# A change to a kernel

A Trainium2 kernel in Tile. Each change is traced through the code before it is run; then its result is given, and at the end why.

## The inputs

From the reference program:

~~~python
D_MODEL = 1024
BATCH = 1
SEQ = 1024
DEPTH = 2
CTX_LEN = 256
GRID_W = 64
EPS = 1e-6
NEG_INF = -1e30
GLA_HEADS = 6
GLA_DK = 32
GLA_DV = 64
GLA_LOWRANK = 16
GLA_TAU = 16.0
GLA_CHUNK = 16
ROPE_BASE = 10000.0
SC_WIDTH = 256
SC_GROUPS = 4
NA_HEADS = 6
NA_DH = 64
NA_WIN_ROWS = 8
NA_WIN_COLS = 16
FFN_DIM = 2816
GLA_QK = GLA_HEADS * GLA_DK
GLA_V = GLA_HEADS * GLA_DV
NA_W = NA_HEADS * NA_DH
MIX_WIDTH = GLA_V + SC_WIDTH + NA_W
IN_SPLIT = (GLA_QK, GLA_QK, GLA_V, GLA_LOWRANK, GLA_LOWRANK, GLA_V,
            SC_WIDTH, SC_WIDTH, SC_WIDTH, NA_W, NA_W, NA_W)
IN_WIDTH = 2 * GLA_QK + 2 * GLA_V + 2 * GLA_LOWRANK + 3 * SC_WIDTH + 3 * NA_W
kernel_name = "hybrid_gla_shortconv_natten_dit"
_drawn_inputs = setup_inputs
def setup_inputs(seed: int = 0) -> dict:
    key = jax.random.key(seed)
    ks = jax.random.split(key, 24)
    nrm = lambda k, shape, s: jax.random.normal(k, shape, jnp.float32) * s
    return {
        "x": nrm(ks[0], (BATCH, SEQ, D_MODEL), 1.0),
        "c": nrm(ks[1], (BATCH, D_MODEL), 1.0),
        "ctx": nrm(ks[2], (BATCH, CTX_LEN, D_MODEL), 1.0),
        "c_ctx": nrm(ks[3], (D_MODEL,), 1.0),
        "w_ada": nrm(ks[4], (DEPTH, D_MODEL, 6 * D_MODEL), 0.5 * D_MODEL ** -0.5),
        "b_ada": nrm(ks[5], (DEPTH, 6 * D_MODEL), 0.02),
        "norm_mix_g": 1.0 + nrm(ks[6], (DEPTH, D_MODEL), 0.05),
        "norm_ffn_g": 1.0 + nrm(ks[7], (DEPTH, D_MODEL), 0.05),
        "w_in": nrm(ks[8], (DEPTH, D_MODEL, IN_WIDTH), D_MODEL ** -0.5),
        "gla_wg2_fw": nrm(ks[9], (DEPTH, GLA_LOWRANK, GLA_QK), GLA_LOWRANK ** -0.5),
        "gla_bg_fw": nrm(ks[10], (DEPTH, GLA_QK), 0.02),
        "gla_wg2_bw": nrm(ks[11], (DEPTH, GLA_LOWRANK, GLA_QK), GLA_LOWRANK ** -0.5),
        "gla_bg_bw": nrm(ks[12], (DEPTH, GLA_QK), 0.02),
        "gla_norm_g": 1.0 + nrm(ks[13], (DEPTH, GLA_DV), 0.05),
        "sc_conv_w": nrm(ks[14], (DEPTH, 3, SC_WIDTH), 3 ** -0.5),
        "sc_conv_b": nrm(ks[15], (DEPTH, SC_WIDTH), 0.02),
        "na_rpb": nrm(ks[16], (DEPTH, NA_HEADS, 2 * NA_WIN_ROWS - 1, 2 * NA_WIN_COLS - 1), 0.02),
        "w_out": nrm(ks[17], (DEPTH, MIX_WIDTH, D_MODEL), MIX_WIDTH ** -0.5),
        "ffn_w_up": nrm(ks[18], (DEPTH, D_MODEL, 2 * FFN_DIM), D_MODEL ** -0.5),
        "ffn_conv_w": nrm(ks[19], (DEPTH, 3, 2 * FFN_DIM), 3 ** -0.5),
        "ffn_conv_b": nrm(ks[20], (DEPTH, 2 * FFN_DIM), 0.02),
        "ffn_w_down": nrm(ks[21], (DEPTH, FFN_DIM, D_MODEL), FFN_DIM ** -0.5),
        "final_norm_g": 1.0 + nrm(ks[22], (D_MODEL,), 0.05),
    }
def setup_inputs(seed=0):
    import zlib
    import numpy as np
    out = dict(_drawn_inputs(seed))
    spreads = {}
    factors = {'gla_wg2_fw': 2.91,
     'gla_bg_fw': 8.0,
     'gla_wg2_bw': 2.886,
     'gla_bg_bw': 8.0,
     'gla_norm_g': 6.475,
     'sc_conv_b': 8.0,
     'na_rpb': 64.0,
     'ffn_conv_b': 6.868,
     'norm_ffn_g': 2.9}
    for name, (base, spread) in spreads.items():
        noise = np.random.default_rng([zlib.crc32(name.encode()), seed]).standard_normal(out[name].shape)
        drawn = base * np.exp(spread * noise) if base else spread * noise
        out[name] = __import__('jax').numpy.asarray(drawn.astype(out[name].dtype))
    for name, factor in factors.items():
        out[name] = (out[name] * factor).astype(out[name].dtype)
    return out
~~~

## The kernel

This version passes the check below. Parts that the changes do not touch are left out, as marked.

~~~python
from contextlib import ExitStack
import numpy as np
import concourse.bass as bass
import concourse.tile as tile
from concourse import mybir
F32 = mybir.dt.float32
F32R = mybir.dt.float32r
U32 = mybir.dt.uint32
AF = mybir.ActivationFunctionType
ALU = mybir.AluOpType
P = 128
D = 1024
# ... lines 13 to 15 left out
T = NCTX + NLAT
NT = T // P
# ... lines 18 to 28 left out
L0, L1 = slice(NCTX, NCTX + HN), slice(NCTX + HN, T)
# ... lines 30 to 37 left out
PB_GNG = PB_BG + 3
PB_GFIN = PB_GNG + 1
NP_COLS = PB_GFIN + 8
# ... lines 41 to 50 left out
SB = 256
# ... lines 52 to 54 left out
def kernel_body(ctx, tc, A, n_layers=2):
    nc = tc.nc
    V, S, G, PE, SY = nc.vector, nc.scalar, nc.gpsimd, nc.tensor, nc.sync
    PSUM = bass.MemoryType.PSUM
    DRAM = bass.MemoryType.DRAM
# ... lines 60 to 64 left out
    pD = ctx.enter_context(tc.tile_pool(name="pD", bufs=1, space=DRAM))
    PS = {}
    def open_pool(name, side, bufs=1):
        return tc.alloc_tile_pool(name=name, bufs=bufs, side=side, reuse_waits="tile")
    def open_psum(**kinds):
        for key, bufs in kinds.items():
# ... lines 71 to 75 left out
    def bank(n=512):
        return PS["s"].tile([P, 512], F32, tag="s", name="sb_")[:, :n]
    def dbank():
        return PS["d"].tile([P, 512], F32, tag="d", name="db_")
    def const(name, shape, dt=F32):
        t = pc.tile(shape, dt, tag="c_" + name, name="c_" + name)
        SY.dma_start(out=t, in_=A[name])
# ... lines 83 to 88 left out
    prm = [const(f"prm{l}", [P, NP_COLS]) for l in range(n_layers)]
    nbg = [pc.tile([P, 3], F32, tag=f"nbg{l}", name=f"nbg{l}") for l in range(n_layers)]
    for l in range(n_layers):
        V.tensor_scalar(out=nbg[l], in0=prm[l][:, PB_BG:PB_BG + 3], scalar1=-1.0, scalar2=None, op0=ALU.mult)
    eps_t = pc.tile([P, 1], F32, tag="eps", name="eps")
    V.memset(eps_t, EPS)
    mod = [pc.tile([P, 48, 2], F32, tag=f"mod{l}", name=f"mod{l}") for l in range(n_layers)]
    am = [[pc.tile([P, 8, 2], F32, tag=f"am{l}_{i}", name=f"am{l}_{i}") for i in range(2)]
          for l in range(n_layers)]
    gf = pc.tile([P, 8], F32, tag="gf", name="gf")
    V.tensor_scalar(out=gf, in0=prm[n_layers - 1][:, PB_GFIN:PB_GFIN + 8], scalar1=-0.5, scalar2=None,
                    op0=ALU.mult)
# ... lines 101 to 108 left out
    def wunit(src, n=1024, pool=None):
        st = pW.tile([P, n], F32, tag="wst", name="wst", bufs=2)
        SY.dma_start(out=st, in_=src)
# ... lines 112 to 115 left out
        with tc.high_priority():
            S.activation(out=hi, in_=st, func=AF.Copy)
            V.tensor_tensor(out=lo, in0=st, in1=hi.bitcast(F32), op=ALU.subtract)
        return hi, lo
    def mm3(ps, whi, wlo, hhi, hlo, first, last):
        PE.matmul(ps, whi, hhi, start=first, stop=False)
        PE.matmul(ps, whi, hlo, start=False, stop=False)
        PE.matmul(ps, wlo, hhi, start=False, stop=last)
    cT = pc.tile([P, 46], F32, tag="cT", name="cT")
    SY.dma_start(out=cT, in_=A["cT"])
# ... lines 126 to 128 left out
    def ada_steps(l, j0, nj, bufs=2):
        gw = nj * 32
        acc, st = [], {}
        def load(k):
            st[k] = ada_pool[0].tile([P, 4 * gw], F32, tag="ada_w", name="ada_w", bufs=bufs)
            SY.dma_start(out=st[k], in_=A["w_ada"][l, k * P:(k + 1) * P, j0 * P:(j0 + nj) * P])
        def step(k):
# ... lines 136 to 141 left out
            ps = dbank() if "d" in PS else bank()
            for g in range(4):
                PE.matmul(ps[32 * g:32 * g + 32, :gw], cT[:, 2 * k:2 * k + 32], st[k][:, g * gw:(g + 1) * gw],
# ... lines 145 to 149 left out
            if k == KD - 1:
                pt = dbank() if "d" in PS else bank()
                for s in range(nj // 4):
                    PE.transpose(pt[:, s * P:(s + 1) * P], acc[0][:, s * P:(s + 1) * P], ident)
# ... lines 154 to 161 left out
    def ada_chain(l, j0s, nj):
        gw = nj * 32
        todo, st, acc = [(j0, k) for j0 in j0s for k in range(KD)], {}, {}
        def load(i):
            j0, k = todo[i]
            st[i] = ada_pool[0].tile([P, 4 * gw], F32, tag="ada_w", name="ada_w")
            SY.dma_start(out=st[i], in_=A["w_ada"][l, k * P:(k + 1) * P, j0 * P:(j0 + nj) * P])
        def step(i):
            j0, k = todo[i]
            ps = bank()
            for g in range(4):
                PE.matmul(ps[32 * g:32 * g + 32, :gw], cT[:, 2 * k:2 * k + 32], st[i][:, g * gw:(g + 1) * gw],
# ... lines 174 to 181 left out
            if k == KD - 1:
                pt = bank()
                for s in range(nj // 4):
                    PE.transpose(pt[:, s * P:(s + 1) * P], acc[j0][:, s * P:(s + 1) * P], ident)
# ... lines 186 to 197 left out
    def ada_scale(l, i, k0=0, k1=KD):
        jt = 8 if i == 0 else 32
        gp = PB_GMIX if i == 0 else PB_GFFN
        a = am[l][i][:, k0:k1]
        V.tensor_scalar(out=a, in0=mod[l][:, jt + k0:jt + k1, :], scalar1=1.0, scalar2=-0.5,
                        op0=ALU.add, op1=ALU.mult)
        V.tensor_tensor(out=a, in0=a, in1=prm[l][:, gp + k0:gp + k1][:, :, None].to_broadcast([P, k1 - k0, 2]),
                        op=ALU.mult)
    def rstd(pool, tb, after_ffn, nsq=2, nw=2):
        t0, n = tb
# ... lines 208 to 211 left out
        else:
            ms = dbank() if "d" in PS else bank()
        for e in range(2):
# ... lines 215 to 223 left out
            PE.matmul(ms[:, :n], ones, acc[:, :n], start=(e == 0), stop=(e == 1))
        y = pool.tile([P, 512], F32, tag="n_acc0", name="n_y")
        w = pool.tile([P, 512], F32, tag="n_acc1" if nw == 2 else "n_w", name="n_w", bufs=nw)
        S.activation(out=y[:, :n], in_=ms[:, :n], func=AF.Ln, bias=eps_t[:, 0:1])
        S.activation(out=y[:, :n], in_=y[:, :n], func=AF.Exp, scale=-0.5)
        S.activation(out=w[:, :n], in_=y[:, :n], func=AF.Square)
        V.scalar_tensor_tensor(out=w[:, :n], in0=ms[:, :n], scalar=EPS, in1=w[:, :n],
                               op0=ALU.add, op1=ALU.mult)
        V.scalar_tensor_tensor(out=w[:, :n], in0=w[:, :n], scalar=-3.0, in1=y[:, :n],
                               op0=ALU.add, op1=ALU.mult)
# ... lines 234 to 237 left out
            return
        pinned[0] = last_silu[0]
        with tc.issue_after(last_silu[0].ins):
            S.preload_act_table_set("natural_log_exp_and_others")
    def scaled(out, k, t0, n, g, w):
        V.scalar_tensor_tensor(out=out, in0=X[k][:, t0:t0 + n], scalar=g, in1=w[:, :n],
                               op0=ALU.mult, op1=ALU.mult)
    def modulated(pool, l, i, tb, w):
        t0, n = tb
        v = 1 if t0 == 0 else 0
        for k in range(KD):
            hh, hl = H[k]
            if pool is None:
                t = X[k][:, t0:t0 + n]
            elif k % 2 == 0:
                t2 = pool[k // 2 % 2].tile([P, T], F32, tag="f_v", name="n_t")
                t = t2[:, 0:512]
            else:
                t = t2[:, 512:NLAT]
            scaled(t[:, :n], k, t0, n, am[l][i][:, k, v:v + 1], w)
            sh = mod[l][:, (0 if i == 0 else 24) + k, v:v + 1]
            S.activation(out=hh[:, t0:t0 + n], in_=t[:, :n], func=AF.Identity, bias=sh)
            V.scalar_tensor_tensor(out=hl[:, t0:t0 + n], in0=t[:, :n], scalar=sh,
                                   in1=hh[:, t0:t0 + n].bitcast(F32), op0=ALU.add, op1=ALU.subtract)
    def in_proj_steps(l, ct, tbs, evac):
        whi, wlo = wunit(A["win"][l, ct])
        for tb in tbs:
            run_background(1)
            t0, n = tb
            ps = dbank()
            for k in range(KD):
                mm3(ps[:, :n], whi[:, k * P:(k + 1) * P], wlo[:, k * P:(k + 1) * P],
                    H[k][0][:, t0:t0 + n], H[k][1][:, t0:t0 + n], k == 0, k == KD - 1)
                if k < KD - 1:
                    yield n
            with tc.high_priority():
                evac(ps, t0, n)
            yield n
    def norm_in(pool, stats, l, tiles):
        pin_exp_ln()
        for k in range(KD):
            halloc(k)
        ws = [wunit(A["win"][l, ct]) for ct, _ in tiles]
        first = [None]
        def products(i, t0, n):
            (whi, wlo), evac = ws[i], tiles[i][1]
            ps = dbank()
            for k in range(KD):
                mm3(ps[:, :n], whi[:, k * P:(k + 1) * P], wlo[:, k * P:(k + 1) * P],
                    H[k][0][:, t0:t0 + n], H[k][1][:, t0:t0 + n], k == 0, k == KD - 1)
            with tc.high_priority():
                evac(ps, t0, n)
        for b, tb in enumerate(TB_NEXT):
            if b == 0:
                with tc.high_priority():
                    w = rstd(stats, tb, True)
            modulated(pool, l, 0, tb, w)
            for i in range(len(tiles)):
                if tb[0] > 0:
                    products(i, *tb)
                if i == 0 and b + 1 < len(TB_NEXT):
                    w = rstd(stats, TB_NEXT[b + 1], True)
    def in_proj(l, ct, tbs, evac):
        for _ in in_proj_steps(l, ct, tbs, evac):
            pass
    dense = []
    fn = [0]
    def fill(cols):
        while dense and (cols is None or cols > 0):
            try:
                n = next(dense[0])
                cols = None if cols is None else cols - n
            except StopIteration:
# ... lines 311 to 318 stand in the diff
        for name, src, shape, dt in (("wg", f"wg{l}", [P, 3, P], F32),
                                     ("smask", "smask", [P, TG[0][1]], F32), ("zmask", "zmask", [P, 4, 32], F32)):
            cst[name] = pA.tile(shape, dt, tag="gc_" + name, name="gc_" + name)
            SY.dma_start(out=cst[name], in_=A[src])
        vtok = pA.tile([P, NT, 384], F32, tag="vtok", name="vtok")
        cosT = pA.tile([P, NLAT], F32, tag="g_D0", name="g_cos")
        sinT = pA.tile([P, NLAT], F32, tag="g_St", name="g_sin")
        SY.dma_start(out=cosT, in_=A["cos"])
        SY.dma_start(out=sinT, in_=A["sin"])
        for i, ct in enumerate(T_QK):
            def ev_qk(ps, t0, n, i=i):
                raw = pB.tile([P, 512], F32, tag="p_raw", name="p_raw", bufs=2)
                S.activation(out=raw[:, :n], in_=ps[:, :n], func=AF.Copy, scale=qs1[:, i:i + 1])
                if t0 >= NCTX:
                    c0 = t0 - NCTX
                    sh = pB.tile([P, 512], F32R, tag="p_lo", name="p_lo", bufs=2).bitcast(F32)
                    V.stream_shuffle(sh[:, :n], raw[:, :n], [j ^ 1 for j in range(32)])
                    V.tensor_tensor(out=raw[:, :n], in0=raw[:, :n], in1=cosT[:, c0:c0 + n], op=ALU.mult)
# ... lines 337 to 342 stand in the diff
        ps = dbank()
        for k in range(KD):
            for i in range(2):
                for g, (t0, n) in enumerate(TG):
                    PE.matmul(ps[32 * g:32 * g + 32, :n], w[:, 32 * k:32 * k + 32],
                              H[k][i][:, t0:t0 + n].bitcast(F32),
                              start=(k == 0 and i == 0), stop=(k == KD - 1 and i == 1))
        for g, (t0, n) in enumerate(TG):
            S.activation(out=glr[32 * g:32 * g + 32, :n], in_=ps[32 * g:32 * g + 32, :n], func=AF.Copy)
        for i, ct in enumerate(T_V):
            def ev_v(ps, t0, n, i=i):
                raw = pB.tile([P, 512], F32, tag="p_raw", name="p_raw", bufs=2)
                S.activation(out=raw[:, :n], in_=ps[:, :n], func=AF.Copy)
                pt = bank()
                for s in range(n // P):
                    PE.transpose(pt[:, s * P:(s + 1) * P], raw[:, s * P:(s + 1) * P], ident)
# ... lines 359 to 373 stand in the diff
            S.activation(out=raw[:, :n], in_=ps[:, :n], func=AF.Copy)
            SY.dma_start(out=rd[l][p, :, t0:t0 + n], in_=raw[:, :n])
        return T_R[p], ev_r
    def log_sigmoid(pool, src, n, bias, tag):
        a = pool.tile([P, TG[0][1]], F32, tag=tag + "a", name=tag + "a")[:, :n]
        m = pool.tile([P, TG[0][1]], F32, tag=tag + "m", name=tag + "m")[:, :n]
        if bias is None:
            S.activation(out=a[:, :n], in_=src, func=AF.Abs)
            S.activation(out=m[:, :n], in_=src, func=AF.Relu, scale=-1.0)
        else:
            S.activation(out=a[:, :n], in_=src, func=AF.Abs, bias=bias[0])
            S.activation(out=m[:, :n], in_=src, func=AF.Relu, scale=-1.0, bias=bias[1])
# ... lines 386 to 397 stand in the diff
        bg = (prm[l][:, PB_BG + p:PB_BG + p + 1], nbg[l][:, p:p + 1])
        for g, (t0, n) in enumerate(TG):
            r = slice(32 * g, 32 * g + 32)
            fill(FZ)
            z = bank(n)
            PE.matmul(z, wgt[r, p, :], glr[r, :n], start=True, stop=True)
            m, a = log_sigmoid(pA, z, n, bg, "g_y")
            V.tensor_tensor(out=m[:, :n], in0=m[:, :n], in1=a[:, :n], op=ALU.add)
            V.tensor_tensor_scan(Pc[0:64, t0:t0 + n], smask[0:64, :n], m[0:64, :n], 0.0, ALU.mult, ALU.add)
            V.tensor_tensor_scan(Pc[64:128, t0:t0 + n][:, ::-1], smask[64:128, :n][:, ::-1],
                                 m[64:128, :n][:, ::-1], 0.0, ALU.mult, ALU.add)
        P3 = Pc.rearrange("p (t c) -> p t c", c=P)
        Rf = pA.tile([P, NT, 4], F32, tag="g_Rf", name="g_Rf")
        V.tensor_copy(out=Rf[0:64, :, 1:4], in_=P3[0:64, :, 31:127:32])
        V.tensor_copy(out=Rf[0:64, :, 0:1], in_=P3[0:64, :, 127:128])
        V.tensor_copy(out=Rf[64:128, :, 1:4], in_=P3[64:128, :, 32:128:32])
        V.tensor_copy(out=Rf[64:128, :, 0:1], in_=P3[64:128, :, 0:1])
        Ds = pA.tile([P, NT], F32, tag="g_Ds", name="g_Ds")
        V.memset(Ds[:, 0:1], 0.0)
        S.activation(out=Ds[0:64, 1:NT], in_=Rf[0:64, 0:NT - 1, 0], func=AF.Exp, scale=IT)
        S.activation(out=Ds[64:128, 1:3], in_=Rf[64:128, 0:2, 0][:, ::-1], func=AF.Exp, scale=IT)
        S.activation(out=Ds[64:128, 3:NT], in_=Rf[64:128, 3:NT, 0][:, ::-1], func=AF.Exp, scale=IT)
        D0 = pA.tile([P, P, NT], F32, tag="g_D0", name="g_D0")
        S.activation(out=D0, in_=Ds[:, None, :].to_broadcast([P, P, NT]), func=AF.Copy)
        qt, qr = QROWS[p]
        kt, kr = KROWS[p]
        def load2(tag, tile_i, row, t0, n):
            t = w256(tag, 2)
            for h in range(2):
                SY.dma_start(out=t[64 * h:64 * h + 64, :n], in_=qkd[l][tile_i, row:row + 64, t0:t0 + n])
            return t
        for t0 in range(0, T, SB):
            n, ti, nt = SB, t0 // P, SB // P
            kk = load2("g_k", kt, kr, t0, n)
            e = w256("g_e0", 2)
            G.tensor_tensor(out=e.rearrange("p (t c) -> p t c", c=P),
                            in0=Rf[:, ti:ti + nt, 0:1].to_broadcast([P, nt, P]),
                            in1=P3[:, ti:ti + nt, :], op=ALU.subtract)
            S.activation(out=e, in_=e, func=AF.Exp, scale=IT)
            V.tensor_tensor(out=e, in0=e, in1=kk, op=ALU.mult)
            fill(FS)
            pt = bank(n)
            for s in range(nt):
                PE.transpose(pt[:, s * P:(s + 1) * P], e[:, s * P:(s + 1) * P], ident)
            ket = w256("g_ket", 2)
            S.activation(out=ket, in_=pt, func=AF.Copy)
            fill(FS)
            u = bank(n)
            for s in range(nt):
                PE.matmul(u[:, s * P:(s + 1) * P], ket[:, s * P:(s + 1) * P],
                          vtok[:, ti + s, p * P:(p + 1) * P], start=True, stop=True)
            u3 = u.rearrange("p (t c) -> p c t", c=P)
            nf = min(nt, NT - 1 - ti)
            lo = 3 if ti == 2 else ti
            nb = ti + nt - lo
            s_hi = (2 if ti < 2 else 12) - lo
            for h in range(2):
                rf, rb = slice(32 * h, 32 * h + 32), slice(64 + 32 * h, 96 + 32 * h)
                c = slice(64 * h, 64 * h + 64)
                S.activation(out=St[rf, c, ti + 1:ti + 1 + nf], in_=u3[rf, c, 0:nf], func=AF.Copy)
                S.activation(out=St[rb, c, s_hi - nb + 1:s_hi + 1], in_=u3[rb, c, lo - ti:lo - ti + nb][:, :, ::-1],
                             func=AF.Copy)
        Sf = St.rearrange("p c s -> p (c s)")
        V.tensor_tensor_scan(Sf, D0.rearrange("p c s -> p (c s)"), Sf, 0.0, ALU.mult, ALU.add)
        for t0 in range(tbs[0][0], T, SB):
            n, ti, nt = SB, t0 // P, SB // P
            def r3(t, c=P):
# ... lines 465 to 470 stand in the diff
            for j in range(nt):
                sb = (1 if ti < 2 else 11) - ti - j
                G.tensor_copy(out=sw[64:128, j * P:(j + 1) * P], in_=St[64:128, :, sb])
            e0 = w256("g_e0", 2)
            P32 = Pb.rearrange("p (t c) -> p t c", c=32)
            G.tensor_tensor(out=r3(e0, 32), in0=P32, in1=P32[:, :, 15:16].to_broadcast([P, 4 * nt, 32]),
                            op=ALU.subtract)
            g0 = w256("g_g0")
            S.activation(out=g0, in_=e0, func=AF.Exp, scale=IT)
            S.activation(out=e0, in_=e0, func=AF.Exp, scale=-IT)
            k0 = w256("g_k0")
            V.tensor_tensor(out=k0, in0=e0, in1=kk, op=ALU.mult)
# ... lines 483 to 522 stand in the diff
                    PE.matmul(z4[cs, s], k0[:, s * P + 32 * c:s * P + 32 * c + 32], zq0[:, s, :, cs],
                              start=True, stop=True)
# ... lines 525 to 543 stand in the diff
            fill(FO)
            op = bank(n)
            for s in range(nt):
                oc = slice(s * P, (s + 1) * P)
                PE.matmul(op[:, oc], sw[:, oc], qd[:, oc], start=(s == 0), stop=False, skip_group_check=True)
            for s in range(nt):
                oc = slice(s * P, (s + 1) * P)
                for h in range(2):
                    PE.matmul(op[64 * h:64 * h + 64, oc], vtok[:, ti + s, p * P + 64 * h:p * P + 64 * h + 64],
                              at[:, s, h, :], start=False, stop=True, skip_group_check=True)
            o_ = w256("g_o")
            S.activation(out=o_, in_=op, func=AF.Copy)
            sq = w256("g_sq")
            S.activation(out=sq, in_=op, func=AF.Square)
            fill(FO)
            ms = bank(n)
            PE.matmul(ms, bones, sq, start=True, stop=True)
            rt = w256("g_r", 2)
            SY.dma_start(out=rt, in_=rd[l][p, :, t0:t0 + n])
            m, a = log_sigmoid(pA, rt, n, None, "g_y")
            ex = w256("g_sq")
            S.activation(out=ex, in_=ms, func=AF.Ln, bias=eps_t[:, 0:1])
            V.scalar_tensor_tensor(out=ex, in0=ex, scalar=0.5, in1=a, op0=ALU.mult, op1=ALU.add)
            V.tensor_tensor(out=ex, in0=m, in1=ex, op=ALU.add)
            S.activation(out=ex, in_=ex, func=AF.Exp, scale=-1.0)
            V.scalar_tensor_tensor(out=o_, in0=o_, scalar=prm[l][:, PB_GNG:PB_GNG + 1], in1=rt,
                                   op0=ALU.mult, op1=ALU.mult)
            G.tensor_tensor(out=o_, in0=o_, in1=ex, op=ALU.mult)
            SY.dma_start(out=mixd[l][p, :, t0:t0 + n], in_=o_)
    def segs(tbs):
        return ((0, NCTX), (NCTX, NLAT)) if tbs[0][0] == 0 else ((NCTX, NLAT),)
    def conv_taps(v, src, w, tbs, off=0):
        for s0, n in segs(tbs):
            a = s0 + off
            V.scalar_tensor_tensor(out=v[:, s0 + 1:s0 + n], in0=src[:, a:a + n - 1], scalar=w[:, 0:1],
                                   in1=v[:, s0 + 1:s0 + n], op0=ALU.mult, op1=ALU.add)
            V.scalar_tensor_tensor(out=v[:, s0:s0 + n - 1], in0=src[:, a + 1:a + n], scalar=w[:, 2:3],
                                   in1=v[:, s0:s0 + n - 1], op0=ALU.mult, op1=ALU.add)
    def short_conv(l, j, pB, tbs, scv):
        cx = pB.tile([P, T], F32, tag="s_cx", name="s_cx")
        cv = pB.tile([P, T], F32, tag="s_cv", name="s_cv", bufs=2)
        scv.append(cv)
        w = prm[l][:, PB_SCW + 3 * j:PB_SCW + 3 * j + 3]
        bi = prm[l][:, PB_SCB + j:PB_SCB + j + 1]
        def ev_c(ps, t0, n):
            S.activation(out=cx[:, t0:t0 + n], in_=ps[:, :n], func=AF.Copy)
        def ev_x(ps, t0, n):
            V.tensor_tensor(out=cx[:, t0:t0 + n], in0=ps[:, :n], in1=cx[:, t0:t0 + n], op=ALU.mult)
            S.activation(out=cv[:, t0:t0 + n], in_=cx[:, t0:t0 + n], func=AF.Identity, scale=w[:, 1:2], bias=bi)
        def ev_b(ps, t0, n):
            V.tensor_tensor(out=cv[:, t0:t0 + n], in0=ps[:, :n], in1=cv[:, t0:t0 + n], op=ALU.mult)
        yield from in_proj_steps(l, T_SC + 3 * j, tbs, ev_c)
        yield from in_proj_steps(l, T_SC + 3 * j + 1, tbs, ev_x)
        conv_taps(cv, cx, w, tbs)
        yield from in_proj_steps(l, T_SC + 3 * j + 2, tbs, ev_b)
    nq = [pD.tile([3, 64, 2, 2, T], F32, tag=f"nq{l}", name=f"nq{l}") for l in range(n_layers)]
    nk = [pD.tile([2, 3, P, T], F32, tag=f"nk{l}", name=f"nk{l}") for l in range(n_layers)]
    nvd = [pD.tile([3, P, T], F32, tag=f"nvd{l}", name=f"nvd{l}") for l in range(n_layers)]
    def na_proj(l, p, pB):
        last = l == n_layers - 1
        def put(j, ps, t0, n):
            hi = pB.tile([P, 512], F32R, tag="p_hi", name="p_hi", bufs=2)
            lo = pB.tile([P, 512], F32R, tag="p_lo", name="p_lo", bufs=2)
            src, oh, ol = ps[:, :n], hi[:, :n], lo[:, :n]
            if j == 0 and t0 > 0:
                src = src.rearrange("p (r b c) -> p b r c", b=4, r=8)
                oh, ol = (o.rearrange("p (b r c) -> p b r c", b=4, r=8) for o in (oh, ol))
            if j == 0:
                S.activation(out=oh, in_=src, func=AF.Copy, scale=0.125)
                for b in range(4) if t0 > 0 else (slice(None),):
                    o, i, h = ((ol[:, b], src[:, b], oh[:, b]) if t0 > 0 else (ol, src, oh))
                    V.scalar_tensor_tensor(out=o, in0=i, scalar=0.125, in1=h.bitcast(F32),
                                           op0=ALU.mult, op1=ALU.subtract)
            else:
                S.activation(out=oh, in_=src, func=AF.Copy)
                V.tensor_tensor(out=ol, in0=src, in1=oh.bitcast(F32), op=ALU.subtract)
            for part, t in ((0, hi), (1, lo)):
                if j == 0:
                    for h in range(2):
                        SY.dma_start(out=nq[l][p, :, part, h, t0:t0 + n], in_=t[64 * h:64 * h + 64, :n].bitcast(F32))
                else:
                    SY.dma_start(out=nk[l][part, p, :, t0:t0 + n], in_=t[:, :n].bitcast(F32))
# ... lines 626 to 629 left out
        def ev_v(ps, t0, n):
            raw = pB.tile([P, 512], F32, tag="p_raw", name="p_raw", bufs=2)
            V.tensor_copy(out=raw[:, :n], in_=ps[:, :n])
            SY.dma_start(out=nvd[l][p, :, t0:t0 + n], in_=raw[:, :n])
# ... lines 634 to 636 left out
    def na_scores(out3, h, qb, ks, kview):
        PE.matmul(out3, qb[:, 0, h], kview(ks[h]), start=True, stop=False)
        PE.matmul(out3, qb[:, 1, h], kview(ks[h]), start=False, stop=True)
    def na_queries(l, p, pA, c0):
        qb = pA.tile([P, 2, 2, P], F32R, tag="a_q", name="a_q", bufs=4)
        for i in range(2):
            SY.dma_start(out=qb[64 * i:64 * i + 64].rearrange("r a h t -> r (a h) t").bitcast(F32),
                         in_=nq[l][p].rearrange("r a h t -> r (a h) t")[:, :, c0:c0 + P])
        return qb
    def na_softmax(pA, qb, ks, win):
# ... lines 647 to 650 left out
        sc = bank()
# ... lines 652 to 656 left out
        if win is not None:
# ... lines 658 to 660 left out
            for h in range(2):
                sl = bank(nl)
                na_scores(sl.rearrange("p (r c) -> p r c", c=w), h, qb, ks,
                          lambda t: t[:, NCTX:].rearrange("p (r c) -> p r c", c=GW)[:, r0:r0 + NROW, c0:c0 + w])
                V.tensor_tensor_reduce(out=bt[:, h], in0=sl, in1=bt[:, h], scale=1.0, scalar=-3e38,
                                       op0=ALU.add, op1=ALU.max, accum_out=m1[:, h:h + 1])
        context(1)
        if win is not None:
            V.scalar_tensor_tensor(out=nm, in0=m1, scalar=-1.0, in1=nm, op0=ALU.mult, op1=ALU.min)
        for h in range(2):
            S.activation(out=pcx[:, h * NCTX:(h + 1) * NCTX], in_=sc[:, h * NCTX:(h + 1) * NCTX], func=AF.Exp,
                         bias=nm[:, h:h + 1], accum_out=sm[:, h:h + 1])
        if win is not None:
            for h in range(2):
                S.activation(out=bt[:, h], in_=bt[:, h], func=AF.Exp, bias=nm[:, h:h + 1],
                             accum_out=sm[:, 2 + h:3 + h])
            V.tensor_tensor(out=sm[:, 0:2], in0=sm[:, 0:2], in1=sm[:, 2:4], op=ALU.add)
        V.reciprocal(out=sm[:, 0:2], in_=sm[:, 0:2])
        dg = pA.tile([P, 2, P], F32, tag="a_dg", name="a_dg", bufs=2)
        for h in range(2):
            G.tensor_scalar(out=dg[:, h], in0=ident, scalar1=sm[:, h:h + 1], scalar2=float(D), op0=ALU.mult, op1=ALU.mult)
        return pcx, dg
    def na_values(pA, pcx, dg, win, vt, vtc, o, rb):
        chunks = [[], []]
        if win is not None:
            bt, r0, c0, w = win
            w4 = 4 * w
            for h in range(2):
                b = bank()
                for i in range(3):
                    PE.transpose(b[:w4, i * P:(i + 1) * P], bt[:, h, i * w4:(i + 1) * w4], ident)
                pl = pA.tile([P, 3 * P], F32, tag=f"a_pl{h}", name=f"a_pl{h}")
                if h == 0:
                    S.activation(out=pl[:w4], in_=b[:w4, :3 * P], func=AF.Copy)
# ... lines 695 to 697 left out
        b = bank()
        for i in range(4):
            PE.transpose(b[:, i * P:(i + 1) * P], pcx[:, i * P:(i + 1) * P], ident)
        pc_ = pA.tile([P, 512], F32, tag="a_pc", name="a_pc")
        S.activation(out=pc_, in_=b, func=AF.Copy)
# ... lines 703 to 706 left out
        for h in range(2):
            PE.matmul(rb[64 * h:64 * h + 64, :], ones[:, 0:64], dg[:, h], start=True, stop=True)
        nch = len(chunks[0])
        for i in range(nch):
            for h in range(2):
                PE.matmul(o[64 * h:64 * h + 64, :], *chunks[h][i], start=(i == 0), stop=(i == nch - 1))
    def na_pair(l, p, pA, na0):
        last = l == n_layers - 1
        ks = []
        for h in range(2):
            t = pA.tile([P, T], F32R, tag="a_k", name="a_k", bufs=2)
            for i in range(2):
                SY.dma_start(out=t[64 * i:64 * i + 64].bitcast(F32), in_=nk[l][i, p, 64 * h:64 * h + 64])
            ks.append(t)
        vc = pA.tile([P, 16 * 32], F32, tag="a_vw", name="a_vw")[:, :NCTX]
        SY.dma_start(out=vc, in_=nvd[l][p, :, 0:NCTX])
        vtc = pA.tile([P, 2, P], F32, tag="a_vtc", name="a_vtc")
        b = bank()
        for i in range(2):
            PE.transpose(b[:, i * P:(i + 1) * P], vc[:, i * P:(i + 1) * P], ident)
        V.tensor_copy(out=vtc, in_=b[:, :2 * P].rearrange("p (i c) -> p i c", i=2))
        acc = [None]
        def values(i, sx, win, vt, src, view):
            if i == 0:
                acc[0] = bank()
            o, rb = acc[0][:, 0:2 * P], acc[0][:, 2 * P:4 * P]
            na_values(pA, *sx, win, vt, vtc, o[:, i * P:(i + 1) * P], rb[:, i * P:(i + 1) * P])
            if i == 1:
                t = view(na0) if p == 0 else src(pA.tile([P, SB], F32, tag="a_mx", name="a_mx"))
                S.activation(out=t, in_=src(rb), func=AF.Copy)
                V.tensor_tensor(out=t, in0=src(o), in1=t, op=ALU.mult)
                if p > 0:
                    hh, hl = view(H[5 + p][0]), view(H[5 + p][1])
                    S.activation(out=hh, in_=t, func=AF.Copy)
# ... lines 741 to 745 left out
        for cb in range(4):
# ... lines 747 to 749 left out
            SY.dma_start(out=vwf.rearrange("p (r c) -> p r c", c=w),
                         in_=nvd[l][p, :, NCTX:].rearrange("p (r c) -> p r c", c=GW)[:, :, c0:c0 + w])
            vt = pA.tile([P, 4, P], F32, tag="a_vt", name="a_vt", bufs=2)
            for hf in range(2):
# ... lines 754 to 756 left out
                SY.dma_start(out=bt, in_=A["bias_e"][l, p, hf, cb // 3] if w == 24 else A["bias_m"][l, p, hf, cb - 1])
# ... lines 758 to 760 left out
                if hf == 0:
                    b = bank()
                    for i in range(4):
                        PE.transpose(b[:4 * w, i * P:(i + 1) * P], vwf[:, 4 * w * i:4 * w * (i + 1)], ident)
# ... lines 765 to 769 left out
    def split_h(k, src, t0, n):
        S.activation(out=H[k][0][:, t0:t0 + n], in_=src, func=AF.Copy)
        V.tensor_tensor(out=H[k][1][:, t0:t0 + n], in0=src, in1=H[k][0][:, t0:t0 + n].bitcast(F32),
                        op=ALU.subtract)
    def add_x(ps, dt, l, g0, t0, n):
        v = 1 if t0 == 0 else 0
        return V.scalar_tensor_tensor(out=X[dt][:, t0:t0 + n], in0=ps, scalar=mod[l][:, g0 + dt, v:v + 1],
                                      in1=X[dt][:, t0:t0 + n], op0=ALU.mult, op1=ALU.add)
    def w_out_a(l, dt, tbs):
        whi, wlo = wunit(A["wouta"][l, dt], KA * P)
        for t0, n in tbs:
# ... lines 781 to 792 left out
        for t0, n in tbs:
# ... lines 794 to 800 left out
    xf = [pD.tile([KD, P, T], F32, tag=f"xf{l}", name=f"xf{l}") for l in range(n_layers)]
    gd = [pD.tile([FT, P, T], F32, tag=f"gd{l}", name=f"gd{l}") for l in range(n_layers)]
    def norm_up(l, stats, tbs):
        pin_exp_ln()
        sh = mod[l][:, 24:32, :]
        V.tensor_tensor(out=dsh, in0=sh[:, HK:KD, 0], in1=sh[:, 0:HK, 0], op=ALU.subtract)
        for t0, n in tbs:
            for k in range(KD):
                SY.dma_start(out=xf[l][k, :, t0:t0 + n], in_=X[k][:, t0:t0 + n])
# ... lines 810 to 813 left out
    def parts(dst, src, bias):
        hi, lo = dst
        if bias is None:
            S.activation(out=hi, in_=src, func=AF.Copy)
            V.tensor_tensor(out=lo, in0=src, in1=hi.bitcast(F32), op=ALU.subtract)
        else:
            S.activation(out=hi, in_=src, func=AF.Identity, bias=bias)
            V.scalar_tensor_tensor(out=lo, in0=src, scalar=bias, in1=hi.bitcast(F32),
# ... lines 822 to 835 left out
    raw = {}
    def up_load(l, i):
        for j in range(2):
            raw[i, j] = pW.tile([P, D], F32, tag="wst", name="wst", bufs=2)
            SY.dma_start(out=raw[i, j], in_=A["wup"][l, 2 * i + j])
    def split_w(hi, lo, src):
        with tc.high_priority():
            S.activation(out=hi, in_=src, func=AF.Copy)
            V.tensor_tensor(out=lo, in0=src, in1=hi.bitcast(F32), op=ALU.subtract)
        return hi, lo
    def up_unit(i, j, c0=0):
        hi = pW.tile([P, D], F32R, tag="whi", name="whi")
        lo = pW.tile([P, D], F32R, tag="wlo", name="wlo")
        split_w(hi[:, c0:], lo[:, c0:], raw[i, j][:, c0:])
        return hi, lo
    def conv(l, i, j, v, u, s0, n):
# ... lines 852 to 854 left out
        S.activation(out=v[:, s0:s0 + n], in_=u, func=AF.Identity, scale=w[:, 1:2], bias=bi)
        V.scalar_tensor_tensor(out=v[:, s0 + 1:s0 + n], in0=u[:, 0:n - 1], scalar=w[:, 0:1],
                               in1=v[:, s0 + 1:s0 + n], op0=ALU.mult, op1=ALU.add)
        V.scalar_tensor_tensor(out=v[:, s0:s0 + n - 1], in0=u[:, 1:n], scalar=w[:, 2:3],
                               in1=v[:, s0:s0 + n - 1], op0=ALU.mult, op1=ALU.add)
    def gate(l, i, v, t_lo):
        a, b = v[0][:, t_lo:], v[1][:, t_lo:]
        last_silu[0] = S.activation(out=a, in_=a, func=AF.Silu)
        V.tensor_tensor(out=a, in0=a, in1=b, op=ALU.mult)
        (G if i == FT - 1 else SY).dma_start(out=gd[l][i, :, t_lo:], in_=a)
# ... lines 865 to 901 left out
    def ffn_up(l, pU, Tt, tbs):
# ... lines 903 to 910 left out
        def product(ps, w, c0, b, first=True):
            hi, lo = w
            ks = B[b]
            for k, (bh, bl) in enumerate(ks):
                c = slice(c0 + k * P, c0 + (k + 1) * P)
                PE.matmul(ps, hi[:, c], bh, start=first and k == 0, stop=False, skip_group_check=True)
                PE.matmul(ps, hi[:, c], bl, start=False, stop=False, skip_group_check=True)
                PE.matmul(ps, lo[:, c], bh, start=False, stop=k == len(ks) - 1, skip_group_check=True)
        def copy_out(out, ps):
            with tc.high_priority():
                S.activation(out=out, in_=ps, func=AF.Copy)
# ... lines 922 to 924 left out
        def sums12(i):
            a, b = raw[i, 0], raw[i, 1]
# ... lines 927 to 931 left out
        def sums34(i, s):
            a, b = raw[i, 0], raw[i, 1]
# ... lines 934 to 939 left out
        def unit34(i):
            hi = pU.tile([P, D], F32R, tag="s34h", name="s34h")
            lo = pU.tile([P, D], F32R, tag="s34l", name="s34l")
            return split_w(hi, lo, raw[i, 0])
# ... lines 944 to 947 left out
        for tag, n, bufs in (("v1", T, 1), ("v0", T, 2), ("cb", NLAT, 1), ("ca", NLAT, 1 if ctx_too else 2), ("zt", HN, 1)):
# ... lines 949 to 1014 left out
    def ffn_down(l, pF, pX, tbs):
# ... lines 1016 to 1018 left out
        def g_in(f):
            pool = pF[f % 2]
            v = pool.tile([P, T], F32, tag="f_v", name="f_v")
            with tc.issue_after(came[KD // 2 if f == 1 else KD].ins) if f else ExitStack():
                d = SY.dma_start(out=v[:, t_lo:], in_=gd[l][f, :, t_lo:])
# ... lines 1024 to 1032 left out
            highs.append(S.activation(out=gh[:, t_lo:], in_=v[:, t_lo:], func=AF.Copy))
            V.tensor_tensor(out=gl[:, t_lo:], in0=v[:, t_lo:], in1=gh[:, t_lo:].bitcast(F32), op=ALU.subtract)
        def down(fs, ws):
            end = fs[-1] == FT - 1
            for t0, n in tbs[::-1] if not end else TB_END if l == n_layers - 1 else tbs_end:
                for dt in range(KD):
                    ps = bank()
# ... lines 1040 to 1046 left out
        for gi, fs in enumerate(groups):
            for fn_ in groups[gi:gi + 2] if gi == 0 else groups[gi + 1:gi + 2]:
# ... lines 1049 to 1056 left out
                if not X:
                    for k in range(KD):
                        xalloc(pX, k)
                        with tc.issue_after(came[0].ins):
                            came.append(SY.dma_start(out=X[k][:, t_lo:], in_=xf[l][k][:, t_lo:]))
# ... lines 1062 to 1074 left out
    def x_in(tb):
        t0, n = tb
        for k in range(KD):
            SY.dma_start(out=X[k][:, t0:t0 + n], in_=A["xT"][k, :, t0:t0 + n])
    xw = {}
    def x_mod(k, tb):
        t0, n = tb
# ... lines 1082 to 1084 left out
        V.scalar_tensor_tensor(out=xk, in0=xk, scalar=g, in1=xw[t0][:, :n], op0=ALU.mult, op1=ALU.mult)
        S.activation(out=hh, in_=xk, func=AF.Identity, bias=sh)
        V.scalar_tensor_tensor(out=hl, in0=xk, scalar=sh, in1=hh.bitcast(F32), op0=ALU.add, op1=ALU.subtract)
    aw = []
    def ada_load(k):
        w = pN.tile([P, KD, 2, P], F32, tag="ada_k", name="ada_k", bufs=3)
        for h in range(2):
            SY.dma_start(out=w[:, 4 * h:4 * h + 4], in_=A["w_ada0"][k, h])
        aw.append(w)
    def ada_k(k):
        w = aw[k]
        b = bank()
        ps, pt = b[:, :2 * P], b[:, 2 * P:2 * P + 4]
        for h in range(2):
            for g in range(4):
                kk = 4 * h + g
                PE.matmul(ps[32 * g:32 * g + 32, :], cT[:, 2 * kk:2 * kk + 32],
                          w[:, kk].rearrange("p s c -> p (s c)"), start=(h == 0), stop=(h == 1))
        acc = pN.tile([P, 2 * P], F32, tag="ada_a", name="ada_a", bufs=2)
        S.activation(out=acc, in_=ps, func=AF.Copy)
        for s in range(2):
            PE.matmul(pt[:, 2 * s:2 * s + 2], acc[:, s * P:(s + 1) * P], sel, start=True, stop=True)
        V.tensor_tensor(out=mod[0][:, k:2 * KD:KD, :], in0=pt.rearrange("p (s v) -> p s v", s=2),
                        in1=prm[0][:, PB_ADA + k:PB_ADA + 2 * KD:KD][:, :, None].to_broadcast([P, 2, 2]), op=ALU.add)
# ... lines 1109 to 1128 left out
        for p, (whi, wlo), (t0, n), ps in first:
            mm3(ps[:, :n], whi[:, k * P:(k + 1) * P], wlo[:, k * P:(k + 1) * P],
                H[k][0][:, t0:t0 + n], H[k][1][:, t0:t0 + n], k == 0, k == KD - 1)
    for l in range(n_layers):
        last = l == n_layers - 1
# ... lines 1134 to 1144 left out
        if l > 0:
            for k in range(KD):
                SY.dma_start(out=xd[k, :, NCTX:], in_=X[k][:, NCTX:])
# ... lines 1148 to 1152 left out
        if l == 0:
            evacs = [r_out(l, p, pB) for p in range(NR)]
            for p, _, (t0, n), ps in first:
# ... lines 1156 to 1159 left out
        pA = open_pool("pA", "left")
# ... lines 1161 to 1184 left out
        pA = open_pool("pNA", "left")
        t_lo = tbs[0][0]
        for p in range(3):
# ... lines 1188 to 1195 left out
            if p == 0:
                for k in range(2):
                    SY.dma_start(out=mx[k][:, t_lo:], in_=mixd[l][k, :, t_lo:])
# ... lines 1199 to 1202 left out
            if p == 0:
                mx.append(pB.tile([P, T], F32, tag="s_cx", name="mx2"))
                SY.dma_start(out=mx[2][:, t_lo:], in_=mixd[l][2, :, t_lo:])
# ... lines 1206 to 1215 left out
                for k in range(KD):
                    xalloc(pX, k)
                    SY.dma_start(out=X[k][:, t_lo:], in_=(A["xT"] if l == 0 else xd)[k][:, t_lo:])
# ... lines 1219 to 1265 left out
    for tb in TB_END:
        t0, n = tb
        with tc.high_priority():
            w = rstd(pNS, tb, True)
        per = NLAT // n
        for k0 in range(0, KD, per):
# ... lines 1272 to 1275 left out
            SY.dma_start(out=A["outT"][k0:k0 + per, :, t0 - NCTX:t0 - NCTX + n].rearrange("k p t -> p k t"), in_=t)
# ... lines 1277 to 1285 left out
def pack(inputs, n_layers=2):
# ... lines 1287 to 1311 left out
    L = n_layers
# ... lines 1313 to 1345 left out
    for l in range(L):
        pr = np.zeros((P, NP_COLS), f32)
        pr[:, PB_ADA:PB_ADA + 48] = _ft(g["b_ada"][l], 48)
        pr[:, PB_GMIX:PB_GMIX + 8] = _ft(g["norm_mix_g"][l], 8)
        pr[:, PB_GFFN:PB_GFFN + 8] = _ft(g["norm_ffn_g"][l], 8)
        pr[:, PB_FCW:PB_FCW + 132] = g["ffn_conv_w"][l].reshape(3, 44, P).transpose(2, 1, 0).reshape(P, 132)
        pr[:, PB_FCB:PB_FCB + 44] = _ft(g["ffn_conv_b"][l], 44)
        pr[:, PB_SCW:PB_SCW + 6] = g["sc_conv_w"][l].reshape(3, 2, P).transpose(2, 1, 0).reshape(P, 6)
        pr[:, PB_SCB:PB_SCB + 2] = _ft(g["sc_conv_b"][l], 2)
        bf, bb = g["gla_bg_fw"][l].reshape(3, 64), g["gla_bg_bw"][l].reshape(3, 64)
        pr[:, PB_BG:PB_BG + 3] = np.concatenate([bf, bb], axis=1).T
        pr[:, PB_GNG] = np.tile(g["gla_norm_g"][l], 2)
        pr[:, PB_GFIN:PB_GFIN + 8] = _ft(g["final_norm_g"], 8)
        A[f"prm{l}"] = pr
# ... lines 1360 to 1401 left out
~~~

## The check

Each version is built for the chip and then run in the instruction-level simulator with its race detector on. The run must end, and the outputs must be finite and agree with the reference within bounds. A version can fail by a data race, a semaphore race, a deadlock, NaN or inf, wrong values, a read of memory that it has not written, or a refusal by the build. The simulator fills memory that was never written with NaN and refuses most reads of bytes that still belong to an earlier tile. Tile gives a tile its slot at its first write; tiles of one tag take their slots in the order in which the code first writes them, while other ready work may be reordered; a deadlock over slots is found when the kernel is built. The race detector takes semaphore waits and drains, with what follows from them, as order. Queue order serves between TensorE's matmuls and transposes, except in the row-tile case below; on another engine it does not order a compute instruction's write after an earlier compute instruction's read, whatever the distance. It also counts as data races, when nothing orders them, two engines on one PSUM bank and 32-partition quadrant, reads included; two matmuls from different row tiles of one tiling mode into one bank and quadrant; and two Pool instructions in which different Q7 cores both read or both write the same 16 partitions, the cores being counted from each operand's start partition. A wait on an engine's compute instruction covers its earlier compute instructions. Most reads of SBUF or PSUM bytes last written under another tensor's name are refused, padding included.

## Change 1, to the kernel above

~~~diff
--- before.py
+++ after.py
@@ -311,8 +311,11 @@
                 dense.pop(0)
     mixd = [pD.tile([3, P, T], F32, tag=f"mixd{l}", name=f"mixd{l}") for l in range(n_layers)]
     qkd = [pD.tile([3, P, T], F32, tag=f"qkd{l}", name=f"qkd{l}") for l in range(n_layers)]
+    md = [pD.tile([3, P, 2, T], F32, tag=f"md{l}", name=f"md{l}") for l in range(n_layers)]
     rd = [pD.tile([3, P, T], F32, tag=f"rd{l}", name=f"rd{l}") for l in range(n_layers)]
     xd = pD.tile([KD, P, T], F32, tag="xd", name="xd")
+    QROWS = ((0, 0), (0, 64), (1, 0))
+    KROWS = ((1, 64), (2, 0), (2, 64))
     def gla_proj(l, pA, pB, tbs_q):
         glr = pA.tile([P, TG[0][1]], F32, tag="glr", name="glr")
         cst = {}
@@ -337,6 +340,15 @@
                     V.tensor_tensor(out=sh[:, :n], in0=sh[:, :n], in1=sinT[:, c0:c0 + n], op=ALU.mult)
                     V.tensor_tensor(out=raw[:, :n], in0=raw[:, :n], in1=sh[:, :n], op=ALU.add)
                 SY.dma_start(out=qkd[l][i, :, t0:t0 + n], in_=raw[:, :n])
+                for row in (0, 64):
+                    isk = (i, row) in KROWS
+                    pr = (KROWS if isk else QROWS).index((i, row))
+                    for d in range(2):
+                        b = d if isk else 1 - d
+                        for lev, c in ((0, 32), (1, 64)):
+                            src, dst = (t.rearrange("p (m b c) -> p m b c", b=2, c=c)[:, :, b] for t in
+                                        (raw[row:row + 64, :n], md[l][pr, 64 * d:64 * d + 64, lev, t0:t0 + n]))
+                            SY.dma_start(out=dst, in_=src)
             in_proj(l, ct, TB_ALL if (i > 0 or l < n_layers - 1) else TB_LAT, ev_qk)
         w = pA.tile([P, KD * 32], F32, tag="g_wglr", name="g_wglr")
         SY.dma_start(out=w, in_=A["wglr"][l])
@@ -359,15 +371,13 @@
                 V.tensor_copy(out=vtok[:, t0 // P:(t0 + n) // P, i * P:(i + 1) * P],
                               in_=pt[:, :n].rearrange("p (s c) -> p s c", c=P))
             in_proj(l, ct, TB_ALL, ev_v)
-        zq0 = pA.tile([P, 2, 4, P], F32, tag="zq0", name="zq0")
-        zq1 = pA.tile([P, 2, 2, P], F32, tag="zq1", name="zq1")
-        zq2 = pA.tile([P, 2, 2, P], F32, tag="zq2", name="zq2")
+        zq = [pA.tile([P, 2, 4, P], F32, tag=f"zq{i}", name=f"zq{i}") for i in range(2)]
         zd = [pA.tile([P, 2, 4, 32], F32, tag=f"zd{i}", name=f"zd{i}") for i in range(2)]
         St = pA.tile([P, P, NT], F32, tag="g_St", name="g_St")
         G.memset(St, 0.0)
-        for z in (zq0, zq1, zq2, *zd):
+        for z in (*zq, *zd):
             G.memset(z, 0.0)
-        return glr, cst, vtok, St, (zq0, zq1, zq2, zd)
+        return glr, cst, vtok, St, (zq, zd)
     def r_out(l, p, pool, tag="p_raw"):
         def ev_r(ps, t0, n):
             raw = pool.tile([P, 512], F32, tag=tag, name="p_raw", bufs=2)
@@ -386,12 +396,10 @@
         S.activation(out=a[:, :n], in_=a[:, :n], func=AF.Exp, scale=-1.0)
         S.activation(out=a[:, :n], in_=a[:, :n], func=AF.Ln, bias=1.0)
         return m, a
-    QROWS = ((0, 0), (0, 64), (1, 0))
-    KROWS = ((1, 64), (2, 0), (2, 64))
     IT = -1.0 / 16.0
     def gla_pair(l, p, pA, glr, cst, vtok, St, zz, tbs):
         wgt, smask, zmask = cst["wg"], cst["smask"], cst["zmask"]
-        zq0, zq1, zq2, zd = zz
+        zq, zd = zz
         def w256(tag, bufs=1):
             return pA.tile([P, SB], F32, tag=tag, name=tag, bufs=bufs)
         Pc = pA.tile([P, T], F32, tag="g_P", name="g_P")
@@ -465,6 +473,9 @@
                 return t.rearrange("p (t c) -> p t c", c=c)
             q = load2("g_q", qt, qr, t0, n)
             kk = load2("g_k", kt, kr, t0, n)
+            mm = pA.tile([P, 2, SB], F32, tag="g_m", name="g_m", bufs=2)
+            SY.dma_start(out=mm, in_=md[l][p, :, :, t0:t0 + n])
+            zq0 = zq[ti // nt % 2]
             Pb = Pc[:, t0:t0 + n]
             sw = w256("g_sw")
             G.tensor_copy(out=r3(sw)[0:64], in_=St[0:64, :, ti:ti + nt].rearrange("p c s -> p s c"))
@@ -483,40 +494,22 @@
             for g in range(4):
                 r = slice(32 * g, 32 * g + 32)
                 V.tensor_tensor(out=zq0[r, :, g, :], in0=r3(q)[r], in1=r3(g0)[r], op=ALU.mult)
-            e2 = w256("g_e2")
-            G.tensor_tensor(out=r3(e2, 64), in0=r3(Pb, 64),
+            ee = pA.tile([P, 2, SB], F32, tag="g_ee", name="g_ee")
+            G.tensor_tensor(out=r3(ee[:, 0], 64), in0=r3(Pb, 64),
                             in1=Rf.rearrange("p t j -> p (t j)")[:, 4 * ti + 1:4 * (ti + nt):2][:, :, None]
                             .to_broadcast([P, 2 * nt, 64]), op=ALU.subtract)
-            S.activation(out=e2, in_=e2, func=AF.Abs)
-            S.activation(out=e2, in_=e2, func=AF.Exp, scale=IT)
-            k2 = w256("g_k2")
-            V.tensor_tensor(out=k2, in0=e2, in1=kk, op=ALU.mult)
-            for g in range(4):
-                r = slice(32 * g, 32 * g + 32)
-                o = 32 if g < 2 else 0
-                V.tensor_tensor(
-                    out=zq2[r, :, g % 2, :].rearrange("p t (h c) -> p t h c", h=2)[:, :, :, o:o + 32],
-                    in0=q[r].rearrange("p (t h c) -> p t h c", h=2, c=64)[:, :, :, o:o + 32],
-                    in1=e2[r].rearrange("p (t h c) -> p t h c", h=2, c=64)[:, :, :, o:o + 32], op=ALU.mult)
-            e1 = w256("g_e1")
-            G.tensor_tensor(out=r3(e1), in0=P3[:, ti:ti + nt],
+            G.tensor_tensor(out=r3(ee[:, 1]), in0=P3[:, ti:ti + nt],
                             in1=Rf[:, ti:ti + nt, 2:3].to_broadcast([P, nt, P]), op=ALU.subtract)
-            S.activation(out=e1, in_=e1, func=AF.Abs)
-            S.activation(out=e1, in_=e1, func=AF.Exp, scale=IT)
-            k1 = w256("g_k1")
-            V.tensor_tensor(out=k1, in0=e1, in1=kk, op=ALU.mult)
-            for g in range(4):
-                r = slice(32 * g, 32 * g + 32)
-                c = slice(64, 128) if g < 2 else slice(0, 64)
-                V.tensor_tensor(out=zq1[r, :, g % 2, c], in0=r3(q)[r, :, c], in1=r3(e1)[r, :, c], op=ALU.mult)
+            S.activation(out=ee, in_=ee, func=AF.Abs)
+            S.activation(out=ee, in_=ee, func=AF.Exp, scale=IT)
+            V.tensor_tensor(out=mm, in0=ee, in1=mm, op=ALU.mult)
             qd = w256("g_qd")
             S.activation(out=qd, in_=Pb, func=AF.Exp, scale=IT)
             V.tensor_tensor(out=qd, in0=qd, in1=q, op=ALU.mult)
             fill(FO)
             zp = bank(n)
             z4 = zp.rearrange("p (t g c) -> p t g c", g=4, c=32)
-            xp = bank()
-            x4 = xp.rearrange("p (t h c) -> p t h c", t=2, h=2)
+            x4 = [bank(n).rearrange("p (t c) -> p t c", c=P) for _ in range(2)]
             for s in range(nt):
                 for c in range(4):
                     cs = slice(32 * c, 32 * c + 32)
@@ -525,19 +518,24 @@
             for s in range(nt):
                 for c in range(4):
                     o = 64 * (c // 2)
-                    PE.matmul(x4[32 * c:32 * c + 32, s, :, o:o + 64], k2[:, s * P + 32 * c:s * P + 32 * c + 32],
-                              zq2[:, s, :, o:o + 64], start=True, stop=True)
+                    for h in range(2):
+                        r = slice(64 * (c % 2) + 32 * h, 64 * (c % 2) + 32 * h + 32)
+                        PE.matmul(x4[h][32 * c:32 * c + 32, s, o:o + 64], mm[r, 0, s * P + 32 * c:s * P + 32 * c + 32],
+                                  mm[r, 0, s * P + o:s * P + o + 64], start=True, stop=True)
             for s in range(nt):
                 for c in range(2):
                     o = 64 * (1 - c)
-                    PE.matmul(x4[64 * c:64 * c + 64, s, :, o:o + 64], k1[:, s * P + 64 * c:s * P + 64 * c + 64],
-                              zq1[:, s, :, o:o + 64], start=True, stop=True)
+                    for h in range(2):
+                        r = slice(64 * c + 32 * h, 64 * c + 32 * h + 32)
+                        PE.matmul(x4[h][64 * c:64 * c + 64, s, o:o + 64], mm[r, 1, s * P + 64 * c:s * P + 64 * c + 64],
+                                  mm[r, 1, s * P + o:s * P + o + 64], start=True, stop=True)
             zdt = zd[ti // nt % 2]
             V.copy_predicated(zdt.rearrange("p t g c -> p t (g c)"),
                               zmask.bitcast(U32).rearrange("p g c -> p (g c)")[:, None, :].to_broadcast([P, nt, P]),
                               zp.rearrange("p (t c) -> p t c", c=P))
             at = pA.tile([P, 2, 2, P], F32, tag="g_at", name="g_at", bufs=2)
-            S.activation(out=at.rearrange("p t h c -> p (t h c)"), in_=xp, func=AF.Copy)
+            for h in range(2):
+                S.activation(out=at[:, :, h], in_=x4[h], func=AF.Copy)
             for c in range(4):
                 cs = slice(32 * c, 32 * c + 32)
                 (V if c < 2 else G).tensor_tensor(out=at[cs, :, :, cs], in0=zdt[cs, :, 0:2], in1=zdt[cs, :, 2:4], op=ALU.add)
~~~

### Trace

1. The diff, in order.
- New DRAM tile `md[l]`, shape [3, P, 2, T]; `QROWS` and `KROWS` move up.
- `ev_qk` gains 8 DMAs per call from `raw` (tag `p_raw`) into `md`.
- `zq0, zq1, zq2` become two tiles `zq0`, `zq1`, each [P, 2, 4, P], both zeroed.
- The old `QROWS`/`KROWS` lines go; `zz` unpacks to `zq, zd`.
- Each 256-token block loads `mm` (tag `g_m`, [P, 2, 256], 2 slots) from `md`; `zq0` alternates.
- `e2, k2, e1, k1` and the `zq1/zq2` fills give way to `ee` (tag `g_ee`) and one in-place product into `mm`; `xp` becomes two PSUM tiles `x4[0]`, `x4[1]` of tag `s`.
- The two matmul loops now contract over 32 partitions `r` and write `x4[h]`.
- The copy into `at` becomes two ScalarE copies.

2. Sizes. SEQ 1024 and CTX_LEN 256 give T = 1280, NT = 10, SB = 256, nt = 2, ti = 0, 2, 4, 6, 8. `zq[ti // nt % 2]` picks 0, 1, 0, 1, 0.

3. Who writes `md`? For tile i and row, `isk` and `pr` are: (0,0) Q0, (0,64) Q1, (1,0) Q2, (1,64) K0, (2,0) K1, (2,64) K2. For d = 0 (partitions 0-63), K writes half b = 0 and Q writes b = 1; for d = 1 the halves swap. With c = 32 a half is 32 of each 64 tokens, with c = 64 it is 64 of each 128. So Q and K together fill every byte of `md[l][pr]` for tokens that both project, and no byte twice. The destinations are disjoint, so the writes do not conflict.

4. Is a missing Q half read in the last layer? `TB_ALL if (i > 0 or l < n_layers - 1) else TB_LAT`: in layer 1, tile 0 (Q0, Q1) skips tokens 0-255, so those halves stay unwritten. The reading loop is `for t0 in range(tbs[0][0], T, SB)`, and the unchanged `q = load2("g_q", qt, qr, t0, n)` reads `qkd` tile 0 over the same tokens, with the same gap. The value of `tbs` is set in lines left out. Since `qkd[1][0]` has no context tokens and the passing `load2` reads it from `tbs[0][0]`, that start is 256 there, and `md` is fully written from 256 on.

5. DMA shapes. Source `raw[row:row+64, :n]` viewed as [64, m, c] with b fixed: for n = 512, c = 32, m = 8 runs of 128 bytes; dim 0 is the partition and later dims step inside the row. Dtypes are F32 on both sides, so no cast is asked of the SP queue. The `mm` load is [128, 2, 256] on both sides. Tile tracks `raw` and `md` and places the waits: the reads of `raw` follow the last `V.tensor_tensor(out=raw...)`, and the load follows the stores.

6. SBUF space in `pA`, per partition. Removed: `zq1`, `zq2` 2 KiB each, `g_e2, g_k2, g_e1, g_k1` 1 KiB each, 8 KiB. Added: the new `zq1` 4 KiB, `g_m` 2 × 2 KiB, `g_ee` 2 KiB, 10 KiB. Growth is 2 KiB; the total cannot be formed from the printed lines. In PSUM a block now holds `zp`, `x4[0]`, `x4[1]` together; the slot count of tag `s` is left out. All three are written before `copy_predicated` and the `at` copies release them, which needs three slots.

7. Values, level 0. `ee[:, 0]` is the old `e2`, and `mm[:, 0]` becomes e times K or Q by half. For c = 0, r = 32h..32h+32 (forward rows), the weights are tokens 0-31 (b = 0, K) and the moving columns 0-63: 0-31 are K·K, 32-63 are K·Q, as wanted. For c = 1, r = 64+32h (backward rows), tokens 32-63 are b = 1, K for d = 1; columns 0-31 are Q, columns 32-63 K·K. The unwanted K·K blocks sit at `x4[h][cs, s, cs]`, and `at[cs, :, :, cs] = zdt + zdt` overwrites exactly these after the copy. Level 1: c = 0 uses K tokens 0-63 against columns 64-127 (Q for d = 0); c = 1 uses backward K tokens 64-127 against columns 0-63 (Q for d = 1). The arithmetic matches the old one.

8. Accumulation bits. Every new matmul has `start=True, stop=True`. The Trainium skill, "PSUM — Partial Sum Buffer", says such a matmul clears bits and not data, so earlier results in the bank survive. Coverage per s: level 0 writes partitions 0-63 × columns 0-63 and 64-127 × 64-127; level 1 writes the two other quarters. The copies read only written bytes.

9. Row tiles. The Trainium skill, "TensorE: Matmul & The Clock Gate", ties the row tile to the start partition of the operands and the column tile to the output's start partition. The old matmuls used all 128 partitions; the new ones use 32. For one bank `x4[h]`, level 0 (32×32 tiling):
- c = 0: rows 32h, quadrant 0.
- c = 1: rows 64+32h, quadrant 1.
- c = 2: rows 32h, quadrant 2.
- c = 3: rows 64+32h, quadrant 3.
Each quadrant of a bank sees one row tile for both s = 0 and s = 1, and h selects another tile, hence another bank. Level 0 alone has no pair of row tiles on one bank and quadrant.

10. Level 1 (32 rows, 64 columns): c = 0 uses rows 32h into quadrants 0-1; c = 1 uses rows 64+32h into quadrants 2-3. Within this loop each quadrant again keeps one row tile.

11. Across the levels. Quadrant 1 of `x4[0]` gets rows 64 at level 0 (c = 1) and rows 0 at level 1 (c = 0); quadrant 2 gets rows 0 and then rows 64. These are different row tiles on one bank and quadrant. Is this a race? One clause of the check counts such pairs only within one tiling mode, and the outputs here are 32 and 64 partitions wide, two modes by shape. The other clause says queue order does not serve across row tiles; it concerns ordering of conflicting accesses, and the bytes differ: level 0 writes quadrant 1 at columns 0-63, level 1 at columns 64-127. Whether the array drains at a change of tile width, the Trainium skill does not say. By the check's wording the pair is not counted.

12. Slot reuse and the neighbours. The `z4` matmuls use 128 rows into `zp`, another bank. A reused slot of tag `s` is written only after the reads of its earlier tile, and those reads wait on all matmuls into that tile, which orders older row-tile writes before newer ones. Each `x4[h]` is read by ScalarE alone.

13. GpSimd and VectorE. The two subtractions into `ee[:, 0]` and `ee[:, 1]` both start at partition 0 on every operand, so each core keeps its 16 partitions. They write disjoint bytes, and `S.activation(out=ee, in_=ee, func=AF.Abs)` waits on both. `V.tensor_tensor(out=mm, in0=ee, in1=mm)` has both inputs at partition 0 and is exactly in place. The removed blocks carried only waits on their own tiles. `zq[i]` keeps zeros off the written blocks, since the fill writes the same `[r, :, g, :]` each time.

14. Weighing. No certain fault was found. The riskiest new access is the level-1 write `x4[h][64 * c:64 * c + 64, s, o:o + 64]` onto quadrants that level 0 wrote from another row tile; it is closed by the different tile width, `32 * c:32 * c + 32` against `64 * c:64 * c + 64`, and by disjoint columns. If the detector takes both as one mode, a data race is reported in the first block. Below that rank the 2 KiB of SBUF growth and the extra PSUM slot. The version is expected to pass.

Verdict before the run: it passes the check (chance of passing: 62 in 100).

### Result

The version passed the check.

## Why change 1 passed

A near version failed with a data race:

~~~text
PsumBankConflict: PSUM bank conflict (core 0): PE WRITE(sb__1848) and the earlier PE WRITE(sb__1848) both use PSUM bank 0, partitions 0-31, and nothing orders them: the earlier instruction is PE instruction #914 and engine PE is only synchronized with PE instructions through #894. PSUM collision: two Tensor Engine matmuls from different row tiles (stationary operands at SBUF partitions 0 and 32, tiling mode 32x32) write the same PSUM bank quadrant (partitions 0-31 and 0-31) without ordering. The PE array runs different row tiles of one tiling mode concurrently; on trn2 this is NRT error 1004 (PSUM_COLLISION) at 4 or more fp32 columns per matmul and silently wrong sums at 1-2 columns.
[cut]
~~~

From that version to this one:

~~~diff
--- before.py
+++ after.py
@@ -510,6 +510,5 @@
             zp = bank(n)
             z4 = zp.rearrange("p (t g c) -> p t g c", g=4, c=32)
-            xp = bank()
-            x4 = xp.rearrange("p (t h c) -> p t h c", t=2, h=2)
+            x4 = [bank(n).rearrange("p (t c) -> p t c", c=P) for _ in range(2)]
             for s in range(nt):
                 for c in range(4):
@@ -522,5 +521,5 @@
                     for h in range(2):
                         r = slice(64 * (c % 2) + 32 * h, 64 * (c % 2) + 32 * h + 32)
-                        PE.matmul(x4[32 * c:32 * c + 32, s, h, o:o + 64], mm[r, 0, s * P + 32 * c:s * P + 32 * c + 32],
+                        PE.matmul(x4[h][32 * c:32 * c + 32, s, o:o + 64], mm[r, 0, s * P + 32 * c:s * P + 32 * c + 32],
                                   mm[r, 0, s * P + o:s * P + o + 64], start=True, stop=True)
             for s in range(nt):
@@ -529,5 +528,5 @@
                     for h in range(2):
                         r = slice(64 * c + 32 * h, 64 * c + 32 * h + 32)
-                        PE.matmul(x4[64 * c:64 * c + 64, s, h, o:o + 64], mm[r, 1, s * P + 64 * c:s * P + 64 * c + 64],
+                        PE.matmul(x4[h][64 * c:64 * c + 64, s, o:o + 64], mm[r, 1, s * P + 64 * c:s * P + 64 * c + 64],
                                   mm[r, 1, s * P + o:s * P + o + 64], start=True, stop=True)
             zdt = zd[ti // nt % 2]
@@ -536,5 +535,6 @@
                               zp.rearrange("p (t c) -> p t c", c=P))
             at = pA.tile([P, 2, 2, P], F32, tag="g_at", name="g_at", bufs=2)
-            S.activation(out=at.rearrange("p t h c -> p (t h c)"), in_=xp, func=AF.Copy)
+            for h in range(2):
+                S.activation(out=at[:, :, h], in_=x4[h], func=AF.Copy)
             for c in range(4):
                 cs = slice(32 * c, 32 * c + 32)
~~~

The new matmuls contract over 32 partitions, `mm[r, ...]`, so each runs in a row tile set by the start of `r`. The rule comes from the message, and the Trainium skill, "PSUM — Partial Sum Buffer", agrees: two matmuls from different row tiles of one tiling mode must not write one bank and quadrant unordered.

In the near version both heads wrote `x4[32 * c:32 * c + 32, s, h, o:o + 64]` inside the single `xp = bank()`. For c = 0, h = 0 and h = 1 give `r` starting at 0 and 32, both into partitions 0-31. That matches "SBUF partitions 0 and 32, tiling mode 32x32", and no other printed matmul has 32 rows and a 32-partition output, so this is the pair. Disjoint columns gave no protection.

The line that keeps this version right is `x4 = [bank(n).rearrange(...) for _ in range(2)]`, indexed `x4[h]`. In one bank, level 0 uses rows 32h, 64+32h, 32h, 64+32h for quadrants 0 to 3: one row tile per quadrant. Level 1 uses 32h for quadrants 0-1 and 64+32h for quadrants 2-3. Quadrants 1 and 2 change row tile between levels, but the outputs are 32 and 64 partitions wide, and the detector did not count that pair. No run on a chip is shown for that pair. The kernel before the change shared `xp` safely because `k2` and `k1` spanned all 128 partitions.

The trace in hindsight. Step 9 decided it: "h selects another tile, hence another bank", with step 10 for level 1. Step 14 is false in part: "and by disjoint columns" closes nothing, since the near version collided with h in different columns of one bank and quadrant. Only the differing tile width, 32 against 64, separates the levels; step 11 leaned on differing bytes in the same way. Step 6 overstates with "which needs three slots": `copy_predicated` waits on no `x4` write and ready work may be reordered, so `zp` can be released before `x4[1]` is first written. Steps 4 and 6 rested on left-out lines (`tbs`, the SBUF total, the slot count of tag `s`). The pass settles, for the simulator, the cross-level pair, the 2 KiB growth, the extra PSUM tile and the coverage of `md` in the last layer.

To carry over. When a change narrows matmul operands to 32-partition slices, list for each PSUM bank and quadrant the start partitions of the operands that write it within one tiling mode; more than one start with no wait or explicit drain between them is a collision, even at disjoint columns.
